# A change to a kernel

A Trainium2 kernel in raw Bass. Each change is traced through the code before it is run; then its result is given, and at the end why.

## The inputs

From the reference program:

~~~python
D_MODEL = 1024
BATCH = 1
SEQ = 256
DEPTH = 2
GRID_W = 64
CTX_LEN = 256
D_MIX = D_MODEL
HEAD_DIM = 64
CONV_CH = D_MIX // 4
CONV_K = 3
ATT_HEADS = D_MIX // 2 // HEAD_DIM
ATT_KV_HEADS = 2
ATT_GROUP = ATT_HEADS // ATT_KV_HEADS
WINDOW = 128
BLOCK = 128
GLA_HEADS = D_MIX // 4 // HEAD_DIM
GLA_DK = HEAD_DIM
GLA_DV = HEAD_DIM
GLA_RANK = 16
GLA_NORMALIZER = 16.0
GLA_CHUNK = 32
D_FF = ((8 * D_MODEL + 3 * 256 - 1) // (3 * 256)) * 256
N_MOD = 6
ROPE_BASE = 10000.0
EPS = 1e-6
COL_SIZES = (CONV_CH, CONV_CH, CONV_CH,
             ATT_HEADS * HEAD_DIM, ATT_KV_HEADS * HEAD_DIM, ATT_KV_HEADS * HEAD_DIM,
             GLA_HEADS * GLA_DK, GLA_HEADS * GLA_DK, GLA_HEADS * GLA_DV, GLA_HEADS * GLA_DV,
             2 * GLA_RANK)
N_IN = sum(COL_SIZES)
COL_SPLITS = tuple(int(v) for v in np.cumsum(COL_SIZES)[:-1])
N_MEM = 256
MLSTM_HEADS = 4
MLSTM_HEAD_DIM = D_MODEL // 16
MLSTM_WIDTH = MLSTM_HEADS * MLSTM_HEAD_DIM
MLSTM_CHUNK = 64
MLSTM_CONV = 4
def setup_inputs(seed=0):
    out = dict(first_inputs(seed))
    for name, value in second_inputs(seed + 1).items():
        if name != "x":
            out[name + "_2"] = value
    return out
def setup_inputs(seed=0):
    import zlib
    import numpy as np
    out = dict(_drawn_inputs(seed))
    spreads = {}
    factors = {'attn_sink': 3.886,
     'gla_norm_g': 3.989,
     'mlstm_b_i_2': 51.435,
     'conf_ln_b_2': 3.094,
     'norm_xattn_w_2': 3.54,
     'norm_final_w_2': 8.481,
     'mlstm_norm_w_2': 3.621}
    for name, (base, spread) in spreads.items():
        noise = np.random.default_rng([zlib.crc32(name.encode()), seed]).standard_normal(out[name].shape)
        drawn = base * np.exp(spread * noise) if base else spread * noise
        out[name] = __import__('jax').numpy.asarray(drawn.astype(out[name].dtype))
    for name, factor in factors.items():
        out[name] = (out[name] * factor).astype(out[name].dtype)
    return out
~~~

## The kernel

This version passes the check below. Parts that the changes do not touch are left out, as marked.

~~~python
from contextlib import ExitStack
import numpy as np
import concourse.bass as bass
from concourse import mybir
F32 = mybir.dt.float32
F32R = mybir.dt.float32r
U8 = mybir.dt.uint8
ALU = mybir.AluOpType
ACT = mybir.ActivationFunctionType
AX = mybir.AxisListType
P = 128
D = 1024
KT = D // P
T = 256
TT = T // P
# ... lines 16 to 18 left out
FT = FF // P
HD = 64
# ... lines 21 to 34 left out
    at, n = {}, 0
# ... lines 36 to 44 left out
        at[name, 0] = (n, n + width)
# ... lines 46 to 48 left out
CONST = {}
N_CONST = 0
for _name, _w in (("mean", P), ("pair", 32), ("ident", P), ("head_mean", P), ("tri", P), ("tri_r", P), ("ones", P),
                  ("strict", P), ("rot", P), ("iota", P), ("masks", 7 * P), ("cos", T), ("sin", T)):
    CONST[_name] = (N_CONST, N_CONST + _w)
    N_CONST += _w
LEVELS = 7
N_FIRST = CONST["pair"][1]
# ... lines 57 to 66 left out
def split_place(s):
    kinds = stream_kinds()
    at = [n for n, kind in enumerate(kinds) if kind == "split"]
    return at[s] if s < len(at) else s - len(at) + len(kinds)
def build(nc, A, y_out):
    with ExitStack() as ctx:
# ... lines 73 to 87 left out
        Z = sb("Z", [P, FT * 2 * T])
        Zr = sb("Zr", [P, FT * 2 * T], F32R, over="Z")
# ... lines 90 to 93 left out
        cst = sb("cst", [P, N_CONST])
# ... lines 95 to 105 left out
        psum = ctx.enter_context(nc.psum_tensor("psum", [P, 8, 512], F32))
        bank = [psum[:, i, :] for i in range(8)]
        Zt = Z[:, :].rearrange("p (f n) -> p f n", n=2 * T)
        hflat = hT[:, :, :].rearrange("p a b -> p (a b)")
        mixflat = mixT[:, :, :].rearrange("p a b -> p (a b)")
        def const(name, lo=0, hi=None):
            a, b = CONST[name]
            return cst[:, a + lo:(b if hi is None else a + hi)]
# ... lines 114 to 128 left out
        def link(e, ins):
            name = f"own_{str(e.engine).split('.')[-1]}"
            ins.then_inc(sem(name), 1)
            await_next(e, name)
# ... lines 133 to 158 left out
        def split_ahead(e, who, more=1, it=0, upto=None):
            wanted[who] = wanted.get(who, AHEAD) + more
            end = wanted[who] if upto is None else min(wanted[who], upto)
            for s in range(splits.get(who, 0), end):
# ... lines 163 to 169 left out
                else:
                    e.wait_ge(sem("piece_rounded"), s + 1 + it * LOOP)
                    e.tensor_tensor(lo, raw, hi.bitcast(F32), ALU.subtract).then_inc(sem("piece_split"), 1)
            splits[who] = end
        def mm(pe, *args, last_of=None, **kw):
            ins = pe.matmul(*args, **kw)
            if last_of:
                ins.then_inc(sem(last_of), 1)
            elif stream["release"]:
                ins.then_inc(sem("piece_used"), 1)
                stream["release"] = False
            return ins
# ... lines 182 to 185 left out
        def pe_products(pe, groups, ready, who=None, late=None, at=range(4), inside=lambda k: None, before=lambda g: None,
# ... lines 187 to 190 left out
            def term(g, k):
# ... lines 192 to 194 left out
                for i, (w, a) in enumerate(((hi, 0), (hi, 1), (lo, 0))):
# ... lines 196 to 200 left out
            for g, group in enumerate(groups):
# ... lines 202 to 223 left out
        def take_products(e, me, groups, who=None, between=lambda g: None, upto=None, at=range(4)):
            for g, (_, rows_, n, evs, held) in enumerate(groups):
# ... lines 226 to 262 left out
        def feature_major(outs, a, b, scale=1.0, rows_=P):
            res = []
            for c, out in enumerate(outs):
# ... lines 266 to 269 left out
        def token_major(outs, first=0, lo=0, n=256, held="new"):
            res = []
            for i, out in enumerate(outs):
# ... lines 273 to 278 left out
        def pe_mean(pe, b, tiles, n0, n1, last_of="mean_square"):
# ... lines 280 to 338 left out
        def dve_rest_tile(dve, segments, k, ready):
            await_next(dve, "h_rounded")
            for a, b, gain, shift, rs in segments:
                hi, lo, z = a_hi[:, k, a:b].bitcast(F32), h_lo[:, k, a:b], hT[:, k, a:b]
                if shift is None:
                    ins = dve.tensor_tensor(lo, z, hi, ALU.subtract)
                else:
                    ins = dve.scalar_tensor_tensor(lo, z, shift(k), hi, ALU.add, ALU.subtract)
# ... lines 347 to 394 left out
        def dve_split_mix(dve, tiles, n):
            for k in tiles:
                await_next(dve, "mix_rounded")
                dve.tensor_tensor(mix_lo[:, k, 0:n], mixT[:, k, 0:n], a_hi[:, k, 0:n].bitcast(F32),
                                  ALU.subtract).then_inc(sem("mix_split"), 1)
        THREE = ((0, 0), (0, 1), (1, 0))
        def hid_parts(f):
            return Zr[:, f * 2 * T:(f + 1) * 2 * T]
        def hid(f, part, of=None):
            at = f * 2 * T + part * T
            return (Zr if of is None else of)[:, at:at + T]
# ... lines 406 to 493 left out
        def dve_ffn(dve, run, off, gains, upto=4, gained=False, between=lambda f: None, down_step=lambda j: None):
            for f in range(FT + 1):
# ... lines 496 to 501 left out
                if f >= 1:
                    dve.wait_ge(sem("hidden_rounded"), run * FT + f)
                    dve.tensor_tensor(hid(f - 1, 1), hid(f - 1, 1, Z), hid(f - 1, 0).bitcast(F32), ALU.subtract)\
# ... lines 505 to 531 left out
        def s_buf(pair, i, e):
            b = 2 * (i % BUF) + e
            return hflat[:, b * 514:(b + 1) * 514] if pair["sinks"] else hT[:, b, 0:T]
        def pt_buf(pair, j, e):
            b = 2 * (j % 2) + e
            return Zt[:, b, :] if pair["sinks"] else Zt[:, 14 + b, T:2 * T]
# ... lines 538 to 541 left out
        def pe_attention(pe, pairs, between=lambda i: None):
# ... lines 543 to 545 left out
            for i in range(n + MIX):
                if i < n:
# ... lines 548 to 552 left out
                    for j in range(len(p["scores"][0])):
                        for e in range(2):
                            l, r, m = p["scores"][e][j]
                            last = j == len(p["scores"][0]) - 1
                            mm(pe, bank[(6 if p["apart"] else 0) + e][:, 0:m], l, r, start=j == 0, stop=last,
                               last_of=("decays_in" if p["apart"] else "scores") if last else None)
                    if i >= 1 and p["apart"]:
                        pe.wait_ge(sem("scores_read"), s_rd + 2 * i)
                    for e in range(2 if p["apart"] else 0):
                        l, r = p["apart"][e]
                        mm(pe, bank[e][:, 0:p["nk"]], l, r, start=True, stop=True, last_of="scores")
                if 0 <= i - TURN < n:
# ... lines 565 to 567 left out
                    for e in range(2):
                        pe.wait_ge(sem("probs"), p_rdy + 2 * j + e + 1)
                        for b in range(p["nk"] // P):
# ... lines 571 to 573 left out
                if i >= MIX:
# ... lines 575 to 578 left out
                    nb = p["nk"] // P
# ... lines 580 to 592 left out
        def act_attention(act, pairs, between=lambda i: None):
            n = len(pairs)
            nm, td, mx, sk = (base(act, x) for x in ("neg_max", "turned", "mixed", "sink_put"))
            for i in range(n + MIX):
                if i < n:
# ... lines 598 to 601 left out
                    for e in range(2):
                        neg = cols(i, NEG_MAX)[:, e:e + 1]
                        if p["apart"]:
                            s = s_buf(p, i, e)[:, 0:p["nk"]]
# ... lines 606 to 609 left out
                        s = s_buf(p, i, e)[:, 0:p["nk"] + (1 if p["sinks"] else 0)]
                        act.activation(s, s, ACT.Exp, bias=neg, accum_out=cols(i, DEN)[:, e:e + 1])\
                           .then_inc(sem("exps"), 1)
                if 0 <= i - TURN < n:
# ... lines 614 to 616 left out
                    for e in range(2):
                        act.wait_ge(sem("turned"), td + 2 * j + e + 1)
                        act.activation(pt_buf(p, j, e)[:, 0:p["nk"]], bank[2 + e][:, 0:p["nk"]], ACT.Copy)\
# ... lines 620 to 631 left out
        def dve_attention(dve, pairs, between=lambda i: None):
            n = len(pairs)
            so, ex, td = (base(dve, x) for x in ("scores", "exps", "turned"))
            for i in range(n + 1):
                if i < n:
                    p = pairs[i]
                    for e in range(2):
                        if p["apart"]:
                            await_next(dve, "decays_in")
                        else:
                            dve.wait_ge(sem("scores"), so + 2 * i + e + 1)
                        if i >= BUF:
                            dve.wait_ge(sem("turned"), td + 2 * (i - BUF) + e + 1)
                        src = bank[(6 if p["apart"] else 0) + e][:, 0:p["nk"]]
                        ins = dve.tensor_tensor_reduce(s_buf(p, i, e)[:, 0:p["nk"]], src, p["mask"], 1.0, p["init"][e],
# ... lines 647 to 654 left out
                if i >= 1:
                    p, j = pairs[i - 1], i - 1
                    den = cols(j, DEN)
                    for e in range(2 if p["apart"] else 0):
                        s = s_buf(p, j, e)[:, 0:p["nk"]]
                        dve.wait_ge(sem("exps"), ex + 2 * j + e + 1)
                        dve.wait_ge(sem("scores"), so + 2 * j + e + 1)
                        dve.tensor_tensor_reduce(s, bank[e][:, 0:p["nk"]], s, HD ** -0.5, 0.0, ALU.mult, ALU.add,
# ... lines 663 to 670 left out
                    for e in range(2):
                        s = s_buf(p, j, e)[:, 0:p["nk"]]
# ... lines 673 to 675 left out
            advance(dve, "scores", 2 * n)
            advance(dve, "exps", 2 * n)
            advance(dve, "turned", 2 * n)
        def pool_sinks(pool, pairs, after):
# ... lines 680 to 682 left out
            for i, p in enumerate(pairs):
                for e in range(2):
                    if i >= BUF:
                        pool.wait_ge(sem("turned"), td + 2 * (i - BUF) + e + 1)
                    pool.tensor_copy(s_buf(p, i, e)[:, p["nk"]:p["nk"] + 1], p["sinks"][e])\
# ... lines 688 to 696 left out
        def b1_groups(layer):
            n = 2 * T if layer == 0 else T
            zt = lambda i, b=n: Zt[:, i, 0:b]
            g = []
            for j, tiles in enumerate(((0, 1), (2, 3), (4, 5))):
# ... lines 702 to 716 left out
        lr_ones = Zt[0:64, 17, :]
        def lrT(d):
            return Zt[32 * d:32 * d + 16, 17, :]
# ... lines 720 to 747 left out
        def pe_mod_columns(pe, m):
            pe.wait_ge(sem("mod_rows"), m + 1)
            for j in range(2):
                mm(pe, column_sums(m)[:, 2 * j:2 * j + 2], mod_row(m)[:, j * P:(j + 1) * P],
                   const("pair", 0, 2), start=True, stop=True, last_of="mod_columns" if j == 1 else None)
# ... lines 753 to 770 left out
        def pe_columns_of(pe, layer, b):
            pe.wait_ge(sem("mod_rows"), EARLY + 2 * layer + b + 1)
            for u in range(2):
                mm(pe, columns_of(b)[:, 32 * u:32 * u + 32], rows_m[:, b, u * P:(u + 1) * P], const("pair"),
                   start=True, stop=True, last_of="mod_columns" if u == 1 else None)
        def dve_mod_take(dve, b, first, m0, m1):
            layer, p = divmod(m0, MOD_PIECES)
            n = m1 - m0
            for u in range(2):
                ins = dve.tensor_tensor(modT[:, layer, 2 * p + u:2 * (p + n):2, :],
                                        columns_of(b)[:, 32 * u + 2 * (m0 - first):32 * u + 2 * (m1 - first)]
                                        .rearrange("p (j s) -> p j s", s=2),
                                        v("b_mod", layer)[:, 2 * p + u:2 * (p + n):2].unsqueeze(2).to_broadcast([P, n, 2]),
                                        ALU.add)
            link(dve, ins)
            for i, name in ((0, "norm1"), (1, "norm2")):
                lo = 8 + 24 * i
                if 2 * p <= lo < 2 * (p + n):
                    ins = dve.scalar_tensor_tensor(a1[:, layer, i, :, :], modT[:, layer, lo:lo + 8, :], 1.0,
                                                   v(name, layer).unsqueeze(2).to_broadcast([P, KT, 2]),
# ... lines 791 to 830 left out
        def dve_first_take(dve, k):
            link(dve, dve.tensor_tensor(modT[:, 0, 0:16, :].rearrange("p (u k) s -> p u k s", u=2)[:, :, k, :],
                                        column_sums(k).rearrange("p (u s) -> p u s", s=2),
                                        v("b_mod", 0, 0, 16).rearrange("p (u k) -> p u k", u=2)[:, :, k:k + 1]
                                        .to_broadcast([P, 2, 2]), ALU.add))
            link(dve, dve.scalar_tensor_tensor(a1[:, 0, 0, k, :], modT[:, 0, 8 + k, :], 1.0,
                                               v("norm1", 0, k, k + 1).to_broadcast([P, 2]), ALU.add, ALU.mult))
# ... lines 838 to 890 left out
        U = Zt[:, 19:22, :].rearrange("p a b -> p (a b)")[:, 0:2 * 2 * 258].rearrange("p (c s n) -> p c s n", c=2, s=2)
        TURNED = Zt[:, 19:22, :].rearrange("p a (b n) -> p (a b) n", n=T)
        GATES_IN, TURNS, DECAYS = 14, 17, 21
        def pe_in_steps(pe, layer):
            def step(g):
                if g == GATES_IN:
                    pe_gla_gates(pe, layer)
                if g == TURNS:
                    pe.wait_ge(sem("neg_abs"), 2 * layer + 2)
                    for j in range(5):
                        mm(pe, bank[4 + j // 2][:, j % 2 * T:(j % 2 + 1) * T], const("rot"), Zt[:, 6 + j, 0:T],
                           start=True, stop=True, last_of="rotated")
                    for t in range(4):
                        ins = pe.transpose(bank[7][:, t * P:(t + 1) * P], Zt[:, 18, t * P:(t + 1) * P], const("ident"))
# ... lines 905 to 937 left out
        def dve_rope(dve):
            await_next(dve, "rotated", 5)
            for j in range(5):
                z, t = Zt[:, 6 + j, 0:T], TURNED[:, j, :]
# ... lines 942 to 946 left out
        def dve_conv(dve, layer, c):
            ns = 2 if layer == 0 else 1
            link(dve, dve.memset(U[:, c, :, :], 0.0))
            seg = lambda i: Zt[:, i + c, 0:ns * T].rearrange("p (s n) -> p s n", s=ns)
# ... lines 951 to 957 left out
        HALVES = (slice(0, HD), slice(HD, P))
        def b1_pairs(layer):
            pairs = []
            for s in range(2 if layer == 0 else 1):
                for t in range(4):
                    for q in range(TT):
                        at = slice(s * T + q * P, s * T + (q + 1) * P)
                        keys = (0, 2 * T) if s == 0 else (T, 2 * T)
                        nk = keys[1] - keys[0]
# ... lines 967 to 971 left out
                        pairs.append(dict(apart=None, nk=nk, mask=mask, init=sinks, sinks=sinks,
                            scores=[[(Zt[r, 6 + t, at], Zt[r, 10, keys[0]:keys[1]], nk)] for r in HALVES],
                            v=[[tok[:, b * 384 + g * HD:b * 384 + (g + 1) * HD] for b in range(keys[0] // P, keys[1] // P)]
                               for g in range(2)],
                            place=[(r, slice(0, P)) for r in HALVES], out=mixT[:, 2 + t, at]))
            return pairs
        gB = [Zt[:, 18 + 2 * d:20 + 2 * d, :] for d in range(2)]
# ... lines 979 to 988 left out
        GQ, GK = Zt[:, 11:13, :], Zt[:, 13:15, :]
# ... lines 990 to 999 left out
        def pe_gla_decays(pe):
            for half in range(2):
                await_next(pe, "log_gates")
                for d in range(2):
                    for c in range(2):
                        for t in (2 * half, 2 * half + 1):
                            mm(pe, bank[4 + 2 * d + c][:, t * P:(t + 1) * P],
                               gG[:, t, d * 256 + c * P:d * 256 + (c + 1) * P],
                               const("tri" if d == 0 else "tri_r"), start=True, stop=True,
# ... lines 1009 to 1018 left out
        def dve_gla_gates(dve):
            for half, (g, t_abs) in enumerate(gate_halves):
# ... lines 1021 to 1082 left out
        def dve_first_decay(dve, layer):
# ... lines 1084 to 1086 left out
            dve.tensor_tensor(e_hi, hi[0], lo[0], ALU.subtract)
            dve.tensor_tensor(e_lo, lo[1], hi[1], ALU.subtract).then_inc(sem("level_decay"), 1)
# ... lines 1089 to 1099 left out
        def act_gla_levels(act, layer):
# ... lines 1101 to 1106 left out
            for l in range(1, LEVELS):
# ... lines 1108 to 1118 left out
                if l in (4, 5):
                    d = l - 4
                    for i, t in enumerate(KEY_TILES[d]):
# ... lines 1122 to 1130 left out
        def dve_gla_levels(dve, layer):
            n = 2 * T if layer == 0 else T
            nt = n // P
            def decay(l):
                h = 1 << l
                for d in range(2):
# ... lines 1137 to 1139 left out
                    mb = m.to_broadcast([P, 2, n // (2 * h), h])
                    a, b, ea, eb = (hi, lo, e_hi, e_lo) if d == 0 else (lo, hi, e_lo, e_hi)
                    dve.tensor_tensor(ea, a, mb, ALU.subtract)
                    dve.tensor_tensor(eb, mb, b, ALU.subtract).then_inc(sem("level_decay"), 1)
# ... lines 1144 to 1153 left out
            for l in range(LEVELS):
# ... lines 1155 to 1168 left out
                mask = lvl_mask[:, l, :].unsqueeze(1).unsqueeze(1).to_broadcast([P, 2, 2, P])
# ... lines 1170 to 1301 left out
        def dve_gla_norm(dve, layer):
            n = 2 * T if layer == 0 else T
            for c in range(2):
# ... lines 1305 to 1307 left out
                dve.tensor_tensor(mixT[:, 6 + c, 0:n], gR[:, c, 0:n], Zt[:, 15 + c, 0:n], ALU.mult)\
                   .then_inc(sem("head_normed"), 1)
            await_next(dve, "head_normed", 2)
            dve_split_mix(dve, (6, 7), n)
        OUT_BANKS, SPLIT_BANKS = (2, 3, 4, 7), (4, 7, 2, 3)
        def out_groups(tiles, n, gains, per_piece):
            res = []
            for d in range(KT):
                c = d % per_piece
                w_ = per_piece * P
                terms = [((lambda w, _, k=k, c=c: w[:, k * w_ + c * P:k * w_ + (c + 1) * P]),
                          (lambda _, p, k=k: mix(p, k, 0, n))) for k in tiles]
                evs = [("resid", xT[:, d, s * T:(s + 1) * T], gains(d, s), s * T, (s + 1) * T) for s in range(n // T)]
                res.append((terms, P, n, evs, "new" if c == 0 else "same"))
            return res
        def out_groups_x_first():
            res = out_groups(range(KT), 2 * T, gate_gain(0, 0), 2)[0:6]
            for s in range(2):
                for d in (6, 7):
                    terms = [((lambda w, _, k=k, c=d % 2: w[:, k * 256 + c * P:k * 256 + (c + 1) * P]),
                              (lambda _, p, k=k, s=s: mix(p, k, s * T, (s + 1) * T))) for k in range(KT)]
                    evs = [("resid", xT[:, d, s * T:(s + 1) * T], gate_gain(0, 0)(d, s), 0, T)]
                    res.append((terms, P, T, evs, "new" if (s, d) == (0, 6) else "same"))
            return res
        def pe_x_first_mean(pe):
            sq = base(pe, "squared")
            await_next(pe, "squares_by_dve")
            mm(pe, bank[5][:, 0:T], const("mean"), hT[:, 5, 0:T], start=True, stop=False)
            for k in (6, 7):
                pe.wait_ge(sem("squared"), sq + k + 1)
                mm(pe, bank[5][:, 0:T], const("mean"), hT[:, k, 0:T], start=False, stop=k == 7,
                   last_of="mean_square" if k == 7 else None)
        def pe_context_last_mean(pe):
            sq = base(pe, "squared")
            for k in (5, 6, 7):
                if k > 5:
                    pe.wait_ge(sem("squared"), sq + k + 3)
                mm(pe, bank[5][:, T:2 * T], const("mean"), hT[:, k, T:2 * T], start=k == 5, stop=k == 7,
                   last_of="mean_square" if k == 7 else None)
            advance(pe, "squared", KT + 2)
        def act_x_first_squares(act, g):
            if g == 0:
                act.preload_act_table_set("natural_log")
            for k in {3: (0, 1), 5: (2, 3), 7: (4, 5, 6, 7)}.get(g, ()):
                act.wait_ge(sem("product_out_dve"), base(act, "product_out_dve") - g + k)
                act_square(act, k, 0, 2 * T if k < 6 else T)
        def act_x_first_norm(act):
            act_rms(act, 5, 0, T)
            for k in range(KT):
                act_apply_tile(act, [b1_segment(0, 1, 0)], k)
                if k == 4:
                    for tile in (6, 7):
                        act.wait_ge(sem("product_out_dve"), base(act, "product_out_dve") - 7 + tile)
                        act_square(act, tile, T, 2 * T)
        def dve_x_first_sums(dve, g):
            for k in {3: (1,), 5: (2, 3), 6: (4, 5)}.get(g, ()):
                dve_sum_squares(dve, k, 0, 2 * T, k == 5)
        def dve_x_first_norm(dve, rest):
            advance(dve, "squared", KT + 2)
            await_next(dve, "inverse_rms")
            for k in range(KT):
                dve_norm_tile(dve, [b1_segment(0, 1, 0)], k)
                if k:
                    dve_rest_tile(dve, [b1_segment(0, 1, 0)], k - 1, "h_split")
                if k == 2:
                    take_products(dve, "dve", rest, "dve", at=SPLIT_BANKS[1:])
            dve_rest_tile(dve, [b1_segment(0, 1, 0)], KT - 1, "h_split")
        CONTEXT_MEAN = 2
        def pe_context_step(pe, f):
            if f == CONTEXT_MEAN:
                pe_context_last_mean(pe)
        def act_context_step(act, f):
            if f == CONTEXT_MEAN + 1:
                act_rms(act, 5, T, 2 * T)
                act.preload_act_table_set("silu_and_others")
            act_later_half(act, b1_segment(0, 1, 1), CONTEXT_MEAN + 2)(f)
        def dve_context_step(dve, f):
            if f == CONTEXT_MEAN + 2:
                await_next(dve, "inverse_rms")
            dve_later_half(dve, b1_segment(0, 1, 1), CONTEXT_MEAN + 2)(f)
        UP = mixT[:, 0:5, :].rearrange("p a b -> p (a b)")[:, 0:4 * 259].rearrange("p (c n) -> p c n", c=4)
        CP = mixflat[:, 1040:1040 + 2 * 288].rearrange("p (c n) -> p c n", c=2)
        CPS = mixflat[:, 1792:1792 + 8 * 284].rearrange("p (c g n) -> p c g n", c=2, g=4)
# ... lines 1391 to 1400 stand in the diff
        MIXER_BANKS = (0, 1, 6, 7)
        def mv(t, h):
            return tok[:, t * 768 + h * HD:t * 768 + (h + 1) * HD]
        def fv(t, h):
            return tok[:, t * 768 + 256 + h * HD:t * 768 + 256 + (h + 1) * HD]
        def z2(i):
            return Zt[:, i, 0:T]
        def b2_groups(layer):
            g = feature_major([z2(8), z2(9)], 0, T)
            g += feature_major([z2(6), z2(7)], 0, T)
            for c in range(2):
                terms, rows_, n, _, held = g[c]
                g[c] = (terms, rows_, n, [("function", z2(8 + c), ACT.Sigmoid)], held)
                terms, rows_, n, _, held = g[2 + c]
                g[2 + c] = (terms, rows_, n, [("gated", CP[:, c, 30:30 + T], z2(8 + c), act_outs[layer] + c + 1)], held)
            g += feature_major([UP[:, 0, 3:259], UP[:, 1, 3:259]], 0, T)
            g += feature_major([UP[:, 2, 3:259], UP[:, 3, 3:259]], 0, T)
            g += token_major([SG[:, t, :] for t in range(2)], n=16)
            g += token_major([tok[:, t * 768:t * 768 + 256] for t in range(2)])
            for out, (terms, rows_, n, _, held) in zip((z2(4), z2(5)), feature_major([None, None], 0, T)):
                g.append((terms, rows_, n, [("function", out, ACT.Sigmoid)], held))
            for j in range(2):
                g += feature_major([z2(10 + 2 * j), z2(11 + 2 * j)], 0, T, HD ** -0.5)
            for j in range(2):
                g += feature_major([z2(14 + 2 * j), z2(15 + 2 * j)], 0, T)
            for j in range(2):
                g += token_major([tok[:, t * 768 + 256 + 256 * j:t * 768 + 512 + 256 * j] for t in range(2)])
            return g
        B2_WHO = ["act", "act", "dve", "dve"] + 22 * ["act"]
        act_outs = [0, 0]
        B2_BANKS = (2, 3, 0, 1)
        x_outs = [0, 0]
        gated_outs, heads_before = [0, 0], [0, 0]
        GATES, CONV, SUMS, MEANS, VARS, UNITS = 11, 14, 15, 17, 20, 23
        def pe_mixer(pe, layer):
            def step(g):
                if g == CONV:
                    w = whole_slot(pe)
                    pe.wait_ge(sem("shifted"), 256 * (layer + 1))
                    for c in range(2):
                        for m in range(8):
                            for q in range(4):
                                at = ((c * 4 + q) * 8 + m) * 32
                                mm(pe, bank[5][32 * q:32 * q + 32, c * T:(c + 1) * T], w[:, at:at + 32],
                                   CPS[:, c, q, 4 * m:4 * m + T], start=m == 0, stop=m == 7,
                                   last_of="conv_sums" if m == 7 and q == 3 else None)
                    stream["release"] = True
# ... lines 1448 to 1453 stand in the diff
                    await_next(pe, "conv_out", 2)
                    for c in range(2):
                        mm(pe, bank[6][:, 0:T], const("mean"), z2(6 + c), start=c == 0, stop=c == 1,
                           last_of="ln_mean" if c == 1 else None)
                if g == VARS:
                    for c in range(2):
                        await_next(pe, "head_squared")
                        mm(pe, bank[7][:, 0:T], const("mean"), z2(8 + c), start=c == 0, stop=c == 1,
                           last_of="head_mean_square" if c == 1 else None)
            return step
        def act_mixer(act, layer):
            def step(g):
                if g == GATES:
                    act_log_sigmoid(act, sc[:, 0:24].rearrange("p (t c) -> p t c", t=2))
                if g == CONV:
                    for c in range(2):
                        await_next(act, "conv_sums")
                        act.activation(z2(6 + c), bank[5][:, c * T:(c + 1) * T], ACT.Identity,
                                       bias=v("c_conv_b", layer, c, c + 1)).then_inc(sem("conv_out"), 1)
                if g == MEANS + 1:
                    for c in range(2):
                        await_next(act, "ln_centred")
                        act.activation(z2(8 + c), z2(6 + c), ACT.Square).then_inc(sem("head_squared"), 1)
                if g == VARS:
                    await_next(act, "head_mean_square")
                    link(act, act.activation(rms2(0), bank[7][:, 0:T], ACT.Ln, bias=EPS, scale=4.0))
                    act.activation(rms2(0), rms2(0), ACT.Exp, scale=-0.5).then_inc(sem("head_rms"), 1)
                if g == UNITS:
                    for c in range(4):
                        await_next(act, "m_conv")
                        act.activation(z2(c), z2(c), ACT.Silu)
                    for c in range(2):
                        await_next(act, "ln_scaled")
                        act.activation(mixT[:, 2 + c, 0:T], z2(6 + c), ACT.Silu, bias=v("ln_b", layer, c, c + 1))\
                           .then_inc(sem("conv_ready"), 1)
                if g == UNITS + 1:
                    act.preload_act_table_set("exp_and_others")
            return step
        def dve_mixer(dve, layer):
            z, t = SG[:, :, 4:16], sc[:, 0:24].rearrange("p (t c) -> p t c", t=2)
            def step(g):
                if g == 0:
                    for c in range(2):
                        dve.memset(CP[:, c, 0:30], 0.0)
                        dve.memset(CP[:, c, 286:288], 0.0)
                        dve.memset(UP[:, 2 * c, 0:3], 0.0)
                        ins = dve.memset(UP[:, 2 * c + 1, 0:3], 0.0)
                    link(dve, ins)
                if g == 3:
                    gated_outs[layer] = base(dve, "product_in_dve")
                if 6 <= g < 10:
                    c = g - 6
                    dve.wait_ge(sem("product_out_act"), act_outs[layer] + 3 + c)
                    w = [v("m_conv_w", layer, 4 * j + c, 4 * j + c + 1) for j in range(4)]
                    link(dve, dve.tensor_scalar(z2(c), UP[:, c, 0:T], w[0], v("m_conv_b", layer, c, c + 1),
                                                ALU.mult, ALU.add))
                    for j in range(1, 4):
                        ins = dve.scalar_tensor_tensor(z2(c), UP[:, c, j:j + T], w[j], z2(c), ALU.mult, ALU.add)
                        if j < 3:
                            link(dve, ins)
                    ins.then_inc(sem("m_conv"), 1)
                if g == GATES:
                    dve.wait_ge(sem("product_out_act"), act_outs[layer] + 8)
                    bias = v("gate_b", layer).unsqueeze(1).to_broadcast([P, 2, 16])
                    link(dve, dve.tensor_tensor(SG[:, :, :], SG[:, :, :], bias, ALU.add))
                    dve_log_sigmoid_a(dve, z, t)
                    link(dve, dve.tensor_scalar(z, z, 0.0, None, ALU.min))
                if g == GATES + 2:
# ... lines 1522 to 1536 stand in the diff
                           .then_inc(sem("ln_centred"), 1)
                if MEANS + 1 < g <= MEANS + 3:
                    dve_decay_columns(dve, 2 * (g - MEANS - 2))
                    dve_decay_columns(dve, 2 * (g - MEANS - 2) + 1)
                if g == VARS + 2:
                    await_next(dve, "ln_centred", 2)
                    await_next(dve, "head_rms")
                    for c in range(2):
                        dve.scalar_tensor_tensor(z2(6 + c), z2(6 + c), v("ln_w", layer, c, c + 1), rms2(0),
                                                 ALU.mult, ALU.mult).then_inc(sem("ln_scaled"), 1)
            return step
        def dve_decay_columns(dve, j):
            f = [SG[:, t, 4 + j:5 + j] for t in range(2)]
            i = [SG[:, t, j:j + 1] for t in range(2)]
            dve.tensor_scalar(BH[:, j, 0:P], const("strict"), f[0], None, ALU.mult)
            both = cst[:, CONST["ones"][0]:CONST["strict"][1]]
            link(dve, dve.tensor_scalar(BH[:, j, P:384], both, f[1], None, ALU.mult))
            dve.scalar_tensor_tensor(BH[:, j, 0:P], const("ident"), i[0], BH[:, j, 0:P], ALU.mult, ALU.add)
            dve.scalar_tensor_tensor(BH[:, j, 256:384], const("ident"), i[1], BH[:, j, 256:384], ALU.mult, ALU.add)
        def decay_pairs(near, far, q):
            if q == 0:
                return [(const("tri"), near, P)]
            return [(const("tri"), far, 256), (const("ones"), near, P)]
        def causal(q):
            return const("masks", 512, 640) if q == 0 else const("masks", 384, 640)
        def fox_pairs():
            pairs = []
            for c in range(4):
# ... lines 1565 to 1572 stand in the diff
        def mlstm_pairs():
            pairs = []
            for c in range(2):
                for q in range(TT):
                    nk, at = (q + 1) * P, slice(q * P, (q + 1) * P)
                    pairs.append(dict(nk=nk, mask=causal(q), init=[FC[:, q, 2 * c + e:2 * c + e + 1] for e in range(2)],
                        sinks=None, apart=[(Zt[r, c, at], Zt[r, 2 + c, 0:nk]) for r in HALVES],
                        scores=[decay_pairs(BH[:, 2 * c + e, 0:P], BH[:, 2 * c + e, P:384], q) for e in range(2)],
                        v=[[mv(t, 2 * c + e) for t in range(q + 1)] for e in range(2)],
                        place=[(r, slice(0, P)) for r in HALVES], out=Zt[:, 6 + c, at]))
            return pairs
        def act_mix_step(act, layer):
            def step(i):
                if i < 2:
                    act.wait_ge(sem("conv_ready"), 2 * layer + i + 1)
                    act_split_mix(act, (2 + i,), T)
                c = (i - 5) // 2
                if i % 2 == 1 and 0 <= c < 4:
                    act.wait_ge(sem("heads_out"), heads_before[layer] + 2 * c + 2)
                    act_split_mix(act, (4 + c,), T)
                if i == 13:
                    act_m_square(act, layer, 0)
            return step
        def dve_mix_step(dve, layer):
            def step(i):
                if i == 0:
                    phase_others(dve)
                    split_ahead(dve, "dve", 0)
                if i in (2, 3):
                    dve_split_mix(dve, (i,), T)
                c = (i - 7) // 2
                if i % 2 == 1 and 0 <= c < 4:
                    dve_split_mix(dve, (4 + c,), T)
            return step
        def act_m_square(act, layer, c):
            act.wait_ge(sem("heads_out"), heads_before[layer] + 10 + 2 * c)
            act.activation(z2(8 + c), z2(6 + c), ACT.Square).then_inc(sem("head_squared"), 1)
        def pe_m_means(pe):
            for c in range(2):
                await_next(pe, "head_squared")
                mm(pe, bank[2 + c][:, 0:T], const("head_mean"), z2(8 + c), start=True, stop=True, last_of="head_mean_square")
        def act_m_norm(act, layer):
            act_m_square(act, layer, 1)
            act.preload_act_table_set("natural_log")
            await_next(act, "head_mean_square", 2)
            both = Zt[:, 12:14, T:2 * T]
            link(act, act.activation(both, psum[:, 2:4, 0:T], ACT.Ln, bias=EPS))
            act.activation(both, both, ACT.Exp, scale=-0.5).then_inc(sem("head_rms"), 1)
            for c in range(2):
                await_next(act, "head_normed")
                act_split_mix(act, (c,), T)
        def dve_m_norm(dve, layer):
            await_next(dve, "head_rms")
            for c in range(2):
                link(dve, dve.scalar_tensor_tensor(z2(6 + c), z2(6 + c), v("m_norm", layer, c, c + 1), rms2(c),
                                                   ALU.mult, ALU.mult))
                dve.tensor_tensor(mixT[:, c, 0:T], z2(6 + c), z2(4 + c), ALU.mult).then_inc(sem("head_normed"), 1)
            await_next(dve, "head_normed", 2)
            dve_split_mix(dve, (0, 1), T)
        def key_tile(layer, h):
            return keys[:, h, :] if layer or h < 2 else z2(4 + h)
        FILL_BANKS = (5, 6)
        def key_groups(layer, j):
            return feature_major([key_tile(layer, 2 * j), key_tile(layer, 2 * j + 1)], T, 2 * T)
        def pe_two_means(pe):
            sq = base(pe, "squared")
            for k in (3, 4, 5, 6, 7):
                if k == 3:
                    await_next(pe, "squares_by_dve")
                else:
                    pe.wait_ge(sem("squared"), sq + k + 1)
                mm(pe, bank[4][:, 0:T], const("mean"), hT[:, k, 0:T], start=k == 3, stop=k == 7)
            for k in (3, 4, 5, 6, 7):
                mm(pe, bank[7][:, 0:T], const("mean"), mixT[:, k, 0:T], start=k == 3, stop=k == 7,
                   last_of="two_means" if k == 7 else None)
            advance(pe, "squared", KT)
        def x_groups(layer):
            g = [] if layer else key_groups(0, 1)
            for j in range(2):
                g += token_major([tok[:, t * 768 + 256 * j:t * 768 + 256 * (j + 1)] for t in range(2)], 2)
# ... lines 1653 to 1656 left out
        def x_pairs(layer):
            return [dict(apart=None, nk=T, mask=const("masks", 128, 384), init=[3 * NEG] * 2, sinks=None,
                         scores=[[(Zt[:, h, q * P:(q + 1) * P], key_tile(layer, h), T)] for q in range(TT)],
# ... lines 1660 to 1683 left out
        y_part = [Zr[:, 7680:8704], Zr[:, 6656:7680]]
        silu_b = [Z[:, 8704 + i * 256:8960 + i * 256] for i in range(2)]
        hid_tok = [Z[:, 9216 + i * 256:9472 + i * 256] for i in range(2)]
        place_t = [Zr[:, 9728 + i * 256:9984 + i * 256] for i in range(2)]
        gate_now = Z[:, 10240:10244].rearrange("p (t n) -> p t n", t=2)
        gate_slot = [Z[:, 10248 + 2 * i:10250 + 2 * i] for i in range(2)]
        select = Zr[:, 10496:11008].rearrange("p (t u n) -> p t u n", t=2, u=2)
        g_part = [a_hi[:, 4 * i:4 * i + 4, :].rearrange("p a b -> p (a b)") for i in range(2)]
        g_sums = [psum[:, 6:8, :].rearrange("p a b -> p (a b)"), psum[:, 0:2, :].rearrange("p a b -> p (a b)")]
        def hid_e(f, part):
            return Zr[:, (2 * f + part) * P:(2 * f + part + 1) * P]
        def router_groups():
            return token_major([LG[:, t, :] for t in range(2)], n=N_EXP)
        def dve_router(dve):
            for t in range(2):
                ins = dve.tensor_tensor(CMP[:, t], LG[:, t].unsqueeze(1).to_broadcast([P, N_EXP, N_EXP]),
                                        LG[:, t].unsqueeze(2).to_broadcast([P, N_EXP, N_EXP]), ALU.is_gt)
# ... lines 1701 to 1703 left out
            for j in range(N_EXP - 1):
                m = N_EXP - 1 - j
                link(dve, dve.tensor_tensor(EQ[:, :, 0:m], LG[:, :, j + 1:N_EXP],
                                            LG[:, :, j:j + 1].to_broadcast([P, 2, m]), ALU.is_equal))
                link(dve, dve.tensor_tensor(RK[:, :, j + 1:N_EXP], RK[:, :, j + 1:N_EXP], EQ[:, :, 0:m], ALU.add))
            link(dve, dve.tensor_scalar(RK[:, :, :], RK[:, :, :], 1.5, None, ALU.is_lt))
            dve.tensor_tensor(EX[:, :, :], EX[:, :, :], TOP[:, :, :].to_broadcast([P, 2, N_EXP]), ALU.subtract)\
# ... lines 1711 to 1722 left out
            dve.tensor_tensor(GT[:, :, 0:N_EXP], EX[:, :, :], TOP[:, :, :].to_broadcast([P, 2, N_EXP]), ALU.mult)
# ... lines 1724 to 1731 left out
            for t in range(2):
                for d in range(2):
                    await_next(dve, "turned_rounded")
                    at = slice(d * 512, (d + 1) * 512)
                    dve.tensor_tensor(g_tok[2 + t][:, at], bank[4 + 2 * t + d][:, :], g_tok[t][:, at].bitcast(F32),
                                      ALU.subtract)
# ... lines 1738 to 1747 left out
        def pe_router(pe):
# ... lines 1749 to 1755 left out
            mm(pe, bank[0][:, 0:N_EXP], const("tri"), RK[:, 0, :], start=True, stop=True)
            for b, last in ((1, "tri"), (2, "ones")):
                mm(pe, bank[b][:, 0:N_EXP], const("ones"), RK[:, 0, :], start=True, stop=False)
# ... lines 1759 to 1778 left out
        def pe_gather(pe, pre, r, pair):
            pe.wait_ge(sem(pre + "_selected"), r + 1)
            for k in range(KT if pair else 0):
# ... lines 1782 to 1788 left out
            u = 0 if pair else 1
# ... lines 1790 to 1794 left out
        def act_gather(act, pre, r, i, pair):
            if pair is not None:
                for half in range(2):
                    act.wait_ge(sem(pre + "_gathered"), pair * 2 + half + 1)
# ... lines 1799 to 1803 left out
        def dve_select(dve, pre, following, pair):
            ins = dve.tensor_copy(gate_now[:, :, 0:1], GT[:, :, following[0]])
            for t in range(2):
                for u in range(2 if pair else 0):
# ... lines 1808 to 1810 left out
        def dve_gather(dve, pre, pair):
            for half in range(2):
                dve.wait_ge(sem(pre + "_slots_rounded"), pair * 2 + half + 1)
                at = slice(half * 1024, (half + 1) * 1024)
                dve.tensor_tensor(g_part[1][:, at], g_sums[half], g_part[0][:, at].bitcast(F32), ALU.subtract)\
                   .then_inc(sem(pre + "_slots_split"), 1)
        def pe_expert(pe, pre, r, i, it, pair):
# ... lines 1818 to 1827 left out
            pe.wait_ge(sem(pre + "_slots_split"), pair * 2 + 2)
            for j in range(PAIRS):
                if j >= 2:
                    pe.wait_ge(sem(pre + "_full"), r * PAIRS + j - 1)
                for k in range(KT):
                    if k % 4 == 0:
                        w = piece_slot(pe, it=it)
                    for m, (wp, ap) in enumerate(THREE):
# ... lines 1836 to 1845 left out
            for q in range(2 * FT):
# ... lines 1847 to 1853 left out
                for m, (wp, ap) in enumerate(THREE):
# ... lines 1855 to 1864 left out
        def act_expert(act, pre, r, i, it, pair):
            for j in range(PAIRS + 1):
# ... lines 1867 to 1876 left out
                if j >= 1:
                    act.wait_ge(sem(pre + "_turned"), r * PAIRS + j)
                    out = Zr[:, (j - 1) * 4 * P:j * 4 * P].rearrange("p (c u n) -> p c u n", c=2, u=2)[:, :, 0, :]
                    act.activation(out, bank[2 + (j - 1) % 2][:, 0:T].rearrange("p (c n) -> p c n", c=2), ACT.Copy)\
                       .then_inc(sem(pre + "_rounded"), 1)
            for j in range(PAIRS):
                if j:
                    split_ahead(act, "act", it=it)
                if j == PAIRS // 2 + 1:
# ... lines 1886 to 1889 left out
                    act_gather(act, pre, r + 1, 1 - i, pair + 1 if i == 1 else None)
# ... lines 1891 to 1893 left out
        def dve_expert(dve, pre, r, i, it, pair, following):
            for j in range(PAIRS + 1):
# ... lines 1896 to 1906 left out
                if j >= 1:
                    dve.wait_ge(sem(pre + "_rounded"), r * PAIRS + j)
                    parts = Zr[:, (j - 1) * 4 * P:j * 4 * P].rearrange("p (c u n) -> p c u n", c=2, u=2)
                    dve.tensor_tensor(parts[:, :, 1, :], bank[2 + (j - 1) % 2][:, 0:T].rearrange("p (c n) -> p c n", c=2),
                                      parts[:, :, 0, :].bitcast(F32), ALU.subtract).then_inc(sem(pre + "_hidden"), 1)
                if j in (2, 3):
                    dve_add_scattered(dve, pre, r, (2 * j - 4, 2 * j - 3))
            for j in range(PAIRS):
# ... lines 1915 to 1918 left out
                if j == PAIRS // 2 + 1:
                    dve_split_y(dve, pre, r, i, 0)
                    if i == 1:
                        dve_gather(dve, pre, pair + 1)
            dve_split_y(dve, pre, r, i, 1)
        def dve_split_y(dve, pre, r, i, half):
            at = slice(half * 512, (half + 1) * 512)
            dve.wait_ge(sem(pre + "_y_rounded"), r * 2 + half + 1)
            dve.scalar_tensor_tensor(y_part[1][:, at], bank[4 + half], gate_slot[i][:, 0:1], y_part[0][:, at].bitcast(F32),
                                     ALU.mult, ALU.subtract).then_inc(sem(pre + "_y_split"), 1)
# ... lines 1929 to 1975 left out
        rs_two = Zt[:, 21, :]
# ... lines 1977 to 2031 left out
        def dve_split_mem(dve, layer, tiles):
            for k in tiles:
                await_next(dve, "mem_rounded")
                dve.scalar_tensor_tensor(h_lo[:, k, T:2 * T], xT[:, k, T:2 * T], v("norm_mem", layer, k, k + 1),
                                         a_hi[:, k, T:2 * T].bitcast(F32), ALU.mult, ALU.subtract)\
# ... lines 2037 to 2043 left out
        one = lambda q, s: 1.0
# ... lines 2045 to 2048 left out
        def _(sp):
            sp.dma_start(c_in[:, :], A["c"]).then_inc(sem("c_in"), 16)
            sp.dma_start(cst[:, 0:N_FIRST], A["constants"][:, 0:N_FIRST]).then_inc(sem("consts_in"), 16)
# ... lines 2052 to 2063 left out
            for n in range(SLOTS, 2 * SLOTS):
                sp.wait_ge(sem("piece_used"), n - SLOTS + 1)
                load(n, n % SLOTS)
                if n == SLOTS:
                    sp.dma_start(cst[:, N_FIRST:N_CONST], A["constants"][:, N_FIRST:N_CONST]).then_inc(sem("rest_in"), 16)
# ... lines 2069 to 2343 left out
def constants():
# ... lines 2345 to 2349 left out
    c["tri"] = r[:, None] <= r[None, :]
    c["tri_r"] = r[:, None] >= r[None, :]
    c["ones"] = np.ones((P, P))
    c["strict"] = r[:, None] > r[None, :]
    c["pair"] = r[:, None] % 32 == np.arange(32)[None, :]
# ... lines 2355 to 2363 left out
    after = np.where(r[None, :] >= r[:, None], 0.0, NEG)
# ... lines 2365 to 2373 left out
    for name, (a, b) in CONST.items():
# ... lines 2375 to 2378 left out
        same = (s >> (l + 1)) == (q >> (l + 1))
# ... lines 2380 to 2399 left out
def columns(x, tile=P):
# ... lines 2401 to 2486 left out
~~~

## The check

Each version is built for the chip and then run in the instruction-level simulator with its race detector on. The run must end, and the outputs must be finite and agree with the reference within bounds. A version can fail by a data race, a semaphore race, a deadlock, NaN or inf, wrong values, a read of memory that it has not written, or a refusal by the build. The simulator fills memory that was never written with NaN and refuses most reads of bytes that still belong to an earlier tile.

## Change 1, to the kernel above

~~~diff
--- before.py
+++ after.py
@@ -1391,10 +1391,15 @@
         SG = sc[:, 44:76].rearrange("p (t c) -> p t c", t=2)
         FC = sc[:, 76:84].rearrange("p (t c) -> p t c", t=2)
         BH = Z[:, 18 * 512:18 * 512 + 1536].rearrange("p (h n) -> p h n", h=4)
-        def fox_near(h):
-            return Zt[:, 8 + h // 2, T + h % 2 * P:T + (h % 2 + 1) * P]
-        def fox_far(h):
-            return Zt[:, h, T:2 * T]
+        heads_of = Zr[0:64, 0:4 * 2 * T].rearrange("p (f n) -> p f n", n=2 * T)[:, :, T:2 * T]\
+            .rearrange("p f (u m) -> p f u m", u=2)
+        falls = Zr[0:64, 8 * 2 * T + T:9 * 2 * T]
+        falls_hi = Zr[0:64, 9 * 2 * T + T:10 * 2 * T]
+        LOW = 32
+        def fall_sums(row):
+            return bank[4][row:row + 8, T:2 * T]
+        def fox_head(h):
+            return heads_of[:, h // 2, h % 2, :]
         def rms2(c):
             return Zt[:, 12 + c, T:2 * T]
         MIXER_TILES = (2, 3, 4, 5, 6, 7, 0, 1)
@@ -1448,6 +1453,11 @@
                 if g == SUMS:
                     await_next(pe, "log_f")
                     mm(pe, bank[4][:, 0:4], const("tri"), SG[:, 0, 4:8], start=True, stop=True, last_of=None)
+                    for row in (0, LOW):
+                        f, sums = [SG[:, u, 8:16] for u in range(2)], fall_sums(row)
+                        mm(pe, sums[:, 0:P], f[0], const("tri"), start=True, stop=True, last_of=None)
+                        mm(pe, sums[:, P:T], f[0], const("ones"), start=True, stop=False, last_of=None)
+                        mm(pe, sums[:, P:T], f[1], const("tri"), start=False, stop=True, last_of=None)
                     mm(pe, bank[4][:, 8:12], const("ones"), SG[:, 0, 4:8], start=True, stop=False, last_of=None)
                     mm(pe, bank[4][:, 8:12], const("tri"), SG[:, 1, 4:8], start=False, stop=True, last_of="f_sums")
                 if g == MEANS:
@@ -1522,15 +1532,18 @@
                     await_next(dve, "log1p")
                     dve.tensor_tensor(z, z, t, ALU.subtract).then_inc(sem("log_f"), 1)
                     await_next(dve, "log_f")
-                if GATES + 3 <= g < GATES + 7:
-                    for h in (2 * (g - GATES - 3), 2 * (g - GATES - 3) + 1):
-                        f = [SG[:, u, 8 + h:9 + h] for u in range(2)]
-                        dve.tensor_scalar(fox_near(h), const("strict"), f[0], None, ALU.mult)
-                        dve.tensor_scalar(fox_far(h), cst[:, CONST["ones"][0]:CONST["strict"][1]], f[1], None, ALU.mult)
+                if g == GATES + 3:
+                    dve.tensor_copy(heads_of, const("pair", 0, 8)[0:64].rearrange("p (f u) -> p f u", u=2).unsqueeze(3)
+                                    .to_broadcast([64, 4, 2, P]))
+                    link(dve, dve.memset(falls.bitcast(F32), 0.0))
                 if g == MEANS + 1:
                     await_next(dve, "f_sums")
                     dve.tensor_copy(FC[:, 0, :], bank[4][:, 0:4])
                     dve.tensor_copy(FC[:, 1, :], bank[4][:, 8:12])
+                    dve.tensor_scalar(falls[0:8], fall_sums(0), -1.0, None, ALU.mult)
+                    link(dve, dve.tensor_scalar(falls_hi[LOW:LOW + 8], fall_sums(LOW), -1.0, None, ALU.mult))
+                    dve.scalar_tensor_tensor(falls[LOW:LOW + 8], fall_sums(LOW), -1.0,
+                                             falls_hi[LOW:LOW + 8].bitcast(F32), ALU.mult, ALU.subtract)
                     await_next(dve, "ln_mean")
                     for c in range(2):
                         dve.scalar_tensor_tensor(z2(6 + c), bank[6][:, 0:T], -4.0, z2(6 + c), ALU.mult, ALU.add)\
@@ -1565,8 +1578,8 @@
                 for q in range(TT):
                     nk, at = (q + 1) * P, slice(q * P, (q + 1) * P)
                     pairs.append(dict(apart=None, nk=nk, mask=causal(q), init=[3 * NEG] * 2, sinks=None,
-                        scores=[[(Zt[r, 10 + c, at], Zt[r, 14 + c, 0:nk], nk)]
-                                + decay_pairs(fox_near(2 * c + e), fox_far(2 * c + e), q) for e, r in enumerate(HALVES)],
+                        scores=[[(Zt[r, 10 + c, at], Zt[r, 14 + c, 0:nk], nk), (fox_head(2 * c + e), falls[:, 0:nk], nk)]
+                                for e, r in enumerate(HALVES)],
                         v=[[fv(t, 2 * c + e) for t in range(q + 1)] for e in range(2)],
                         place=[(r, slice(0, P)) for r in HALVES], out=mixT[:, 4 + c, at]))
             return pairs
~~~

### Trace

1. The hunks.
 - Views: `fox_near`/`fox_far` are replaced by `heads_of` (Zr partitions 0-63, tiles 0-3, high halves), `falls` (tile 8 high, columns 4352:4608), `falls_hi` (tile 9 high, 4864:5120), and `fall_sums(row)`, which is bank 4, rows row..row+7, columns 256:512.
 - `pe_mixer` at SUMS=15: six small matmuls into bank 4, before `f_sums`.
 - `dve_mixer`: eight pairs of `tensor_scalar` over g=14..17 become one copy and one memset at g=14. At g=18 three reads of bank 4 build `falls`.
 - `fox_pairs`: the decay terms become one term, `(fox_head(2*c+e), falls[:, 0:nk], nk)`.

2. Does the smaller formula mean the same? Old, q=0: `tri` against `strict*f0` gives the sum over k<j<=q of f[j], which is F[q]-F[k]. Old, q=1: `tri` with [ones|strict]*f1 plus `ones` with strict*f0 gives the same over 256 keys. New: the head selector times `falls` gives -F[k]. The missing F[q] is constant along a score row. The row maximum is taken by `tensor_tensor_reduce` in `dve_attention` from `init` = 3*NEG, then `ACT.Exp` uses `bias=neg` and `accum_out` is the denominator. There is no sink (`sinks=None`) to break shift invariance, so the softmax is unchanged. NEG's value is left out; masked entries now hold NEG-F[k] rather than a smaller number. A NEG of ordinary mask size absorbs that.

3. Are the sums right? For row 0, lhsT is `SG[:, 0, 8:16]`, K=128, M=8, and rhs is `tri`, with tri[j,k] = j<=k. Out[h,k] is the inclusive prefix sum. Columns 128:256 get `ones` on f[0], then `tri` on f[1] with `start=False`. Columns 8..15 of SG are those the removed code indexed by `8 + h`, so all eight heads are present. Row 32 repeats this on partitions 32-39.

4. Do the start flags clear something live? The Trainium skill's PSUM page says a first matmul clears bits, not data, over the bank and the quadrants written. The order in quadrant 0 is: [0:4] done, [256:384] done, [384:512] start, then accumulate immediately, with no start between. Quadrant 1 is alike. Then [:, 8:12] start clears all four quadrants, after every earlier group is finished, and its own second matmul follows directly. No partial sum loses its bits.

5. Output at partition 32 with M=8: legal? The column tile comes from the output's start partition, a multiple of 32. CONV writes `bank[5][32*q:32*q+32]` by the same rule. Both outputs have K=128, so there is one row tile, and column tiles may share a bank.

6. PE inputs at SUMS: `await_next(pe, "log_f")` stands in front, and DVE increments it on the subtraction that writes SG. The new matmuls come before the one with `last_of="f_sums"`; matmuls complete in program order, so DVE's `await_next(dve, "f_sums")` covers rows 0-7 and 32-39. They pass `last_of=None`, so a pending `stream["release"]` is consumed by the first of that step, which was already `None`. These matmuls leave the semaphore counts as they were.

7. The selector. Source: `const("pair", 0, 8)[0:64]` is [64,8], with pair[r,c] = (r%32==c); viewed as [64,4,2,1] and broadcast to 128. Destination [64,4,2,128]. Head h=5: f=2, u=1, source column 5, ones at partitions 5 and 37. `fox_head(5)` picks [2,1]. First head 0: partitions 0 and 32. Last head 7: 7 and 39. `pair` lies inside N_FIRST, loaded early, and 1.0 is exact in F32R.

8. `falls` over K=64: the memset covers 64 partitions by 256 columns and is linked. At g=18, `falls[0:8]` takes rounded -F; `falls_hi[32:40]` takes the same rounding of the duplicate sum, linked; `falls[32:40]` takes -F minus hi. Rows 8-31 and 40-63 remain zero. The selector adds rows h and 32+h: hi+lo, so the F32R rounding is mostly recovered. Every byte the matmul reads is written; `falls_hi` is read only where written.

9. Same-engine hazards on DVE: memset then overwrite has `link`; `falls_hi` write then read has `link`. `falls[0:8]` is not read by DVE. The final operation has one PSUM input and one SBUF input, all starting at partition 32. The three-operand forms are fp32-width, so PSUM reads and F32R SBUF writes are in order. The memset through `bitcast(F32)` writes zeros, exact in either format. Whether the builder tracks rounding of F32R producers is not shown.

10. Are the moved regions free? Tiles 0-3, 8 and 9 high halves were all targets of the removed writes. Heads 2,3 wrote tiles 2,3 high at g=15; now it is g=14, one step earlier. Printed uses around that step are `z2(c)`, low halves. z2(8) is 4096:4352, adjacent to `falls` but disjoint. `pt_buf` takes tiles 14-17 high, `rms2` 12-13, BH from 9216. No overlap.

11. Does PE see `falls` before the scores? The writes moved from g<=17 to g=18, after which DVE issues the two `ln_centred` increments in the same step. DVE is strict FIFO. ACT waits `ln_centred`, squares, increments `head_squared`, and PE waits for that twice at VARS=20, before attention. The later write is still inside the chain. The old unincremented near/far writes needed such a later increment too, so no dedicated wait is orphaned.

12. Bank 4 at g=18: DVE reads it while PE goes on. Printed PE work at that time uses banks 2,3,0,1, then 6 and 7. The `FC` reads already touched bank 4 in this window.

13. Row tiles in the score group. For e=1 the QK product uses partitions 64-127 into bank 1, and the selector product uses 0-63 into the same bank. The PSUM page warns that two row tiles of one mode must not write a bank together. Does this happen? Loop order: j=0,e=0 (rows 0-63, bank 0); j=0,e=1 (rows 64-127, bank 1); j=1,e=0 (rows 0-63, bank 0); j=1,e=1 (rows 0-63, bank 1). The last must first pass behind j=1,e=0 in its own rows, at least 128 columns, and that one behind j=0,e=0, equal in length to j=0,e=1. Starts differ by about 4 ns, so the write streams are a whole matmul apart. Matmuls also complete in order. It is separated by timing and queue order, not by a semaphore; a detector strict on row tiles could object. That is the residue.

14. Weighing. Values, initialisation, bits, and ordering close on printed lines. The riskiest new access is PE's read of `falls`, closed by the `ln_centred` increments after it and PE's `head_squared` waits; next is the row-tile sharing of bank 1, which the e-inside-j loop keeps apart. The forecast is a pass, with a PSUM conflict as the leading alternative.

Verdict before the run: it passes the check (chance of passing: 76 in 100).

### Result

The version failed with a data race.

~~~text
PsumBankConflict: PSUM bank conflict (core 0): PE WRITE(psum) and the earlier PE WRITE(psum) both use PSUM bank 1, partitions 0-31, and nothing orders them: the earlier instruction is PE instruction #6647 and engine PE is only synchronized with PE instructions through #6597. PSUM collision: two Tensor Engine matmuls from different row tiles (stationary operands at SBUF partitions 64 and 0, tiling mode 64x128) write the same PSUM bank quadrant (partitions 0-127 and 0-127) without ordering. The PE array runs different row tiles of one tiling mode concurrently; on trn2 this is NRT error 1004 (PSUM_COLLISION) at 4 or more fp32 columns per matmul and silently wrong sums at 1-2 columns.
Prior Instruction I-7696 :  PE Matmult out=[dt.float32@psum_set+512:[[4096, 128], [1, 128]]] in=[dt.float32@Z_54_set+728064:[[11264, 64], [1, 128]], dt.float32@Z_54_set+726016:[[11264, 64], [1, 128]]] start_tensor_calc=True stop_tensor_calc=False tile_size=(64, 128) tile_position=(64, 0) 
Current Instruction I-7698 :  PE Matmult out=[dt.float32@psum_set+512:[[4096, 128], [1, 128]]] in=[dt.float32r@Zr_55_set+4352:[[11264, 64], [1, 128]], dt.float32r@Zr_55_set+384:[[11264, 64], [1, 128]]] start_tensor_calc=False stop_tensor_calc=True tile_size=(64, 128) tile_position=(0, 0)  update:S[scores]++1
~~~

## Trying a fix

Step 13 found it: I-7696 is the e=1 QK product at (64, 0), and I-7698 is the `fox_head` product at (0, 0), both in bank 1. Neither a length estimate nor queue order separates row tiles. The decay term needs all 128 rows, as `decay_pairs` had.

~~~diff
--- before.py
+++ after.py
@@ -1392,7 +1392,7 @@
         FC = sc[:, 76:84].rearrange("p (t c) -> p t c", t=2)
         BH = Z[:, 18 * 512:18 * 512 + 1536].rearrange("p (h n) -> p h n", h=4)
-        heads_of = Zr[0:64, 0:4 * 2 * T].rearrange("p (f n) -> p f n", n=2 * T)[:, :, T:2 * T]\
+        heads_of = Zr[:, 0:4 * 2 * T].rearrange("p (f n) -> p f n", n=2 * T)[:, :, T:2 * T]\
             .rearrange("p f (u m) -> p f u m", u=2)
-        falls = Zr[0:64, 8 * 2 * T + T:9 * 2 * T]
+        falls = Zr[:, 8 * 2 * T + T:9 * 2 * T]
         falls_hi = Zr[0:64, 9 * 2 * T + T:10 * 2 * T]
         LOW = 32
@@ -1534,6 +1534,6 @@
                     await_next(dve, "log_f")
                 if g == GATES + 3:
-                    dve.tensor_copy(heads_of, const("pair", 0, 8)[0:64].rearrange("p (f u) -> p f u", u=2).unsqueeze(3)
-                                    .to_broadcast([64, 4, 2, P]))
+                    dve.tensor_copy(heads_of, const("pair", 0, 8).rearrange("p (f u) -> p f u", u=2).unsqueeze(3)
+                                    .to_broadcast([P, 4, 2, P]))
                     link(dve, dve.memset(falls.bitcast(F32), 0.0))
                 if g == MEANS + 1:
~~~

Both score terms then relate as before the change: a 64-row QK product and a full-height decay product. `pair` also selects rows 64+h and 96+h, but the wider memset makes those rows of `falls` zero, so sums are unchanged. The removed helpers wrote the same columns on all partitions, and no count moves. Remaining risks are a hidden race on `falls` and the precision of the F32R sums; neither has a printed sign against it. Chance of passing: 83 in 100.

The patched version passed the check.

The run confirms that full-height operands clear the conflict and that sums and order hold; it was not run on a chip. The patch cures the fault: the decay term is no longer a 64-row tile. Full height is one cure and not the only one, so "needs all 128 rows" above says too much: a 64-row decay term for e=1 whose operands start at partition 64 would share the row tile of its QK product. That form was not run. The copy and memset now write 128 partitions. The printed lines show no other place to mend.

## Why change 1 failed

The rule that decides is in the message and on the PSUM page of the Trainium skill: different row tiles of one tiling mode run concurrently, and they must not write one bank quadrant without ordering between them.

Before the change, the `decay_pairs` terms had K=128. They used the whole array, so no second 64-row tile wrote bank 1 beside the QK product of e=1.

The page reports error 1004 for such writes on trn2, so a chip is exposed as well. How far the one matmul between this pair would separate them was not run.

The trace in hindsight. Step 13 found the pair in bank 1 and then dismissed it. It took "Starts differ by about 4 ns" and in-order completion as keeping the write streams "a whole matmul apart". On the tensor-engine page, 4 ns is the spacing at which row tiles overlap, and completion in order does not stop two matmuls from writing at the same time. The PSUM page leaves it to software to synchronize different row tiles on one bank. The step itself names the gap: "not by a semaphore".

Comparison with the 128-row `const("tri")` terms would have shown what had protected the old code. Step 14 repeated the error in "which the e-inside-j loop keeps apart" and in counting ordering as closed, and it ranked this second to an access that was ordered. Step 5 applied the row-tile rule properly to bank 4, where K=128.

To carry over. When a matmul with K of 64 or less is added, compare the start partition of its stationary operand with those of the other matmuls that write its PSUM bank, in the same accumulation group or not: different row tiles of one tiling mode on one bank quadrant need a real ordering, and in-order completion or a matmul in between does not supply it.
